# A change to a kernel

A Trainium2 kernel in Tile. Each change is traced through the code before it is run; then its result is given, and at the end why.

## The inputs

From the reference program:

~~~python
D_MODEL = 1024
BATCH = 1
SEQ = 1024
DEPTH = 1
N_HEADS = 8
HEAD_DIM = 64
ATTN_WIDTH = N_HEADS * HEAD_DIM
IDX_HEADS = 8
IDX_DIM = 64
TOPK_MAX = 256
Q_BLOCK = 128
CONV_CH = 512
CONV_WIDTH = 31
D_FF = -(-8 * D_MODEL // (3 * 256)) * 256
N_MOD = 6
EPS = 1e-6
kernel_name = "hybrid_dsa_conformer_gated_block"
_drawn_inputs = setup_inputs
def setup_inputs(seed: int = 0) -> dict:
    key = jax.random.key(seed)
    ks = jax.random.split(key, 20)
    n_in = sum(_in_split_sizes())
    def nrm(k, shape, fan_in, gain=1.0):
        return jax.random.normal(k, shape, jnp.float32) * (gain * fan_in ** -0.5)
    def gain_vec(k, shape):
        return 1.0 + 0.02 * jax.random.normal(k, shape, jnp.float32)
    def small(k, shape):
        return 0.02 * jax.random.normal(k, shape, jnp.float32)
    return {
        "x": jax.random.normal(ks[0], (BATCH, SEQ, D_MODEL), jnp.float32),
        "c": jax.random.normal(ks[1], (BATCH, D_MODEL), jnp.float32),
        "norm_mix_g": gain_vec(ks[2], (DEPTH, D_MODEL)),
        "w_in": nrm(ks[3], (DEPTH, D_MODEL, n_in), D_MODEL),
        "w_dw": nrm(ks[4], (DEPTH, CONV_WIDTH, 1, CONV_CH), CONV_WIDTH),
        "b_dw": small(ks[5], (DEPTH, CONV_CH)),
        "conv_ln_g": gain_vec(ks[6], (DEPTH, CONV_CH)),
        "conv_ln_b": small(ks[7], (DEPTH, CONV_CH)),
        "w_attn_proj": nrm(ks[8], (DEPTH, ATTN_WIDTH, D_MODEL), ATTN_WIDTH),
        "w_conv_proj": nrm(ks[9], (DEPTH, CONV_CH, D_MODEL), CONV_CH),
        "w_out": nrm(ks[10], (DEPTH, D_MODEL, D_MODEL), D_MODEL),
        "norm_ffn_g": gain_vec(ks[11], (DEPTH, D_MODEL)),
        "w_ffn_in": nrm(ks[12], (DEPTH, D_MODEL, 2 * D_FF), D_MODEL),
        "w_ffn_out": nrm(ks[13], (DEPTH, D_FF, D_MODEL), D_FF),
        "w_ada": nrm(ks[14], (DEPTH, D_MODEL, N_MOD * D_MODEL), D_MODEL, 0.5),
        "b_ada": small(ks[15], (DEPTH, N_MOD * D_MODEL)),
        "norm_final_g": gain_vec(ks[16], (D_MODEL,)),
    }
def setup_inputs(seed=0):
    import zlib
    import numpy as np
    out = dict(_drawn_inputs(seed))
    spreads = {}
    factors = {'norm_mix_g': 5.052,
     'b_dw': 8.0,
     'conv_ln_g': 24.801,
     'conv_ln_b': 25.67,
     'norm_ffn_g': 8.0,
     'norm_final_g': 8.029}
    for name, (base, spread) in spreads.items():
        noise = np.random.default_rng([zlib.crc32(name.encode()), seed]).standard_normal(out[name].shape)
        drawn = base * np.exp(spread * noise) if base else spread * noise
        out[name] = __import__('jax').numpy.asarray(drawn.astype(out[name].dtype))
    for name, factor in factors.items():
        out[name] = (out[name] * factor).astype(out[name].dtype)
    return out
~~~

## The kernel

This version passes the check below. Parts that the changes do not touch are left out, as marked.

~~~python
import itertools
import numpy as np
from collections import deque
from contextlib import ExitStack
import concourse.bass as bass
import concourse.tile as tile
from concourse import mybir
from concourse.masks import make_identity
from concourse._compat import with_exitstack
# ... lines 10 to 15 stand in the diff
DRAM = bass.MemoryType.DRAM
P = 128
S = 1024
D = 1024
KC = 8
NH = 8
TB = 8
DFF = 2816
NF = DFF // P
CW = 31
EPS = 1e-6
BIG = 1.0e30
TOPK = 256
RSQRT_MAGIC = float(0x5F3759DF)
C_Q, C_K, C_V, C_QI, C_KI = 0, 512, 1024, 1536, 2048
C_UA, C_UG, C_GA, C_GB = 2120, 2632, 3144, 4168
@with_exitstack
def block_kernel(ctx, tc, x, c, norm_mix_g, w_in, w_dw, b_dw, conv_ln_g, conv_ln_b, w_attn_proj,
                 w_conv_proj, w_out, norm_ffn_g, w_ffn_in, w_ffn_out, w_ada, b_ada, norm_final_g, out):
    nc = tc.nc
    v_ = nc.vector
    s_ = nc.scalar
    g_ = nc.gpsimd
    x = x[0]
    out = out[0]
    w_in = w_in[0]
    w_ffn_in = w_ffn_in[0]
    w_ffn_out = w_ffn_out[0]
    w_ada = w_ada[0]
    w_ap = w_attn_proj[0]
    w_cp = w_conv_proj[0]
    w_o = w_out[0]
    uid = [0]
    def nm(base):
        uid[0] += 1
        return f"{base}_{uid[0]}"
    cpool = ctx.enter_context(tc.tile_pool(name="cpool", bufs=1))
    wpool = ctx.enter_context(tc.tile_pool(name="wpool", bufs=2))
    hpool = ctx.enter_context(tc.tile_pool(name="hpool", bufs=2))
    ps1 = ctx.enter_context(tc.tile_pool(name="ps1", bufs=2, space=PSUM))
    dpool = ctx.enter_context(tc.tile_pool(name="dpool", bufs=1, space=DRAM))
    def pool(stack, name, side="left"):
        return stack.enter_context(tc.tile_pool(name=name, bufs=1, side=side, reuse_waits="tile"))
    def cst(shape, name, dt=F32):
        return cpool.tile(shape, dt, name=name, tag=name)
    def H(name):
        return hpool.tile([P, KC, 2, 512], F32R, name=nm(name), tag="H")
    def pj():
        return ps1.tile([P, 512], F32, name=nm("pj"), tag="pj", bufs=2)
    def pt():
        return ps1.tile([P, 512], F32, name=nm("pt"), tag="pt", bufs=2)
    def pv():
        return ps1.tile([P, 512], F32, name=nm("pv"), tag="pv", bufs=1)
    def qk():
        return ps1.tile([P, 512], F32, name=nm("qk"), tag="qk", bufs=3)
    def dram(name, shape):
        return dpool.tile(list(shape), F32, name=name, tag=name)
    ident = cst([P, P], "ident")
    make_identity(nc, ident)
    ones = cst([P, 1], "ones")
    g_.memset(ones, 1.0)
    def rsqrt(dst, src, n, scale):
        v = cpool.tile([P, n], F32, name=nm("rv"), tag=f"rv{n}", bufs=2)
        hv = cpool.tile([P, n], F32, name=nm("rh"), tag=f"rh{n}", bufs=2)
        tmp = cpool.tile([P, n], F32, name=nm("rs"), tag=f"rs{n}", bufs=2)
        v_.tensor_scalar(v, src, scale, EPS, op0=ALU.mult, op1=ALU.add)
        v_.tensor_scalar(dst.bitcast(I32), v.bitcast(I32), 1, None, op0=ALU.logical_shift_right)
        v_.tensor_scalar(hv, src, -0.5 * scale, -0.5 * EPS, op0=ALU.mult, op1=ALU.add)
        v_.tensor_scalar(dst.bitcast(I32), dst.bitcast(I32), -1.0, RSQRT_MAGIC, op0=ALU.mult, op1=ALU.add)
        for _ in range(3):
            if n == 1:
                v_.scalar_tensor_tensor(tmp, dst, hv, dst, op0=ALU.mult, op1=ALU.mult)
            else:
                v_.tensor_tensor(tmp, hv, dst, op=ALU.mult)
                v_.tensor_tensor(tmp, tmp, dst, op=ALU.mult)
            v_.scalar_tensor_tensor(dst, tmp, 1.5, dst, op0=ALU.add, op1=ALU.mult)
    def after(ins, prev):
        tc.add_manual_dep(ins.ins, prev.ins.name,
                          mybir.DependencyInfo(mybir.DependencyClass.NoSync, mybir.DependencyReason.DATA),
                          reason="order")
    lo_eng = [g_]
    def split_w(st, view, places=None, eng=None):
        hi, lo = places or [wpool.tile([P, 1024], F32R, name=nm(t), tag=t, bufs=2) for t in ("wh", "wl")]
# ... lines 99 to 101 left out
    def load_wcols(w, n0, m=P, nk=KC, places=None, st=None, eng=None):
        if st is None:
            st = wpool.tile([P, 1024], F32, name=nm("ws"), tag="ws", bufs=2)
# ... lines 105 to 124 left out
    cols = cst([P, nrow], "cols")
    dwc = cst([P, CW * 4], "dwc")
# ... lines 127 to 133 left out
    v_.tensor_scalar(ln_half, ln_half, 0.5, None, op0=ALU.mult)
# ... lines 135 to 137 left out
    cact = cst([P, KC], "cact")
    c_col = cols[:, off["c"] : off["c"] + KC]
    s_.activation(cact, c_col, AF.Tanh, scale=0.5)
    v_.scalar_tensor_tensor(cact, cact, 1.0, c_col, op0=ALU.add, op1=ALU.mult)
    v_.tensor_scalar(cact, cact, 0.5, None, op0=ALU.mult)
    mods = cst([P, 48], "mods")
    def norm_tiles(xt, junk):
        n = len(xt)
        ss = cpool.tile([P, n], F32, name=nm("ss"), tag=f"ss{n}", bufs=2)
        rst = cpool.tile([P, n], F32, name=nm("rst"), tag=f"rst{n}", bufs=2)
        for i, t in enumerate(xt):
            s_.activation(junk(i), t, AF.Square, accum_out=ss[:, i : i + 1])
        rsqrt(rst, ss, n, 1.0 / D)
        return rst
    def c_wide(pl):
        t = pl.tile([P, KC, 32], F32, name=nm("c32"), tag="c32", bufs=1)
        g_.memset(t, 0.0)
# ... lines 155 to 158 left out
    sG = cst([P, KC], "sG")
    first_w = []
    with tc.tile_pool(name="start", bufs=1) as st_pool:
        xs, pieces = [], []
        def T(name, tag, bufs, shape=(P, 1024)):
            return st_pool.tile(list(shape), F32, name=nm(name), tag=tag, bufs=bufs)
# ... lines 165 to 200 left out
        def prep_mod(q4):
# ... lines 202 to 215 left out
            ks = slice(2 * q4, 2 * q4 + 2)
# ... lines 217 to 238 left out
            prep_mod(q4)
            prep_h(q4, 0)
            prep_h(q4, 1)
            if q4:
                mm_first(2 * q4 - 2)
                mm_first(2 * q4 - 1)
        mm_first(6)
        mm_first(7)
    def hview(tiles, half, k):
        d = tiles[half][:, k] if not isinstance(tiles[half], list) else tiles[half][k]
        if isinstance(d, tuple):
            return d
        return d[:, 0, :], d[:, 1, :]
    def mm_block(w, rhs, evac, m=P, nk=KC, halves=(0, 1), bank=pj):
        wh, wl = w
        for half in halves:
            p_ = bank()
            for k in range(nk):
                hh, hl = hview(rhs, half, k)
                nc.tensor.matmul(p_[:m], wh[:, k, :], hh, start=(k == 0), stop=False)
                nc.tensor.matmul(p_[:m], wh[:, k, :], hl, start=False, stop=False)
                nc.tensor.matmul(p_[:m], wl[:, k, :], hh, start=False, stop=(k == nk - 1))
            evac(half, p_)
    def mm_steps(load, rhs, evac, m=P, nk=KC, side=0):
        wh, wl = load()
        for half in range(2):
            p_ = pj()
            for k in range(nk):
                hh, hl = hview(rhs, half, k)
                nc.tensor.matmul(p_[:m], wh[:, k, :], hh, start=(k == 0), stop=False)
                nc.tensor.matmul(p_[:m], wh[:, k, :], hl, start=False, stop=False)
                nc.tensor.matmul(p_[:m], wl[:, k, :], hh, start=False, stop=(k == nk - 1))
                if k == nk - 1:
                    evac(half, p_)
                yield
        run_side(side)
    def proj(n0, evac, m=P, side=0, places=None):
        return mm_steps(lambda: load_wcols(w_in, n0, m, places=places), h0, evac, m, side=side)
    fillq = deque()
    owed = [0.0]
    soon = []
    def step():
        if next(fillq[0], fillq) is fillq:
            fillq.popleft()
            return False
        for e in list(soon):
            e[0] -= 1
            if e[0] == 0:
                soon.remove(e)
                e[1]()
        return True
    def fill(n):
        owed[0] += n
        while owed[0] >= 1.0 and fillq:
            if step():
                owed[0] -= 1.0
        if not fillq:
            owed[0] = 0.0
    def drain(gen=None):
        while fillq and (gen is None or gen in fillq):
            step()
        while soon:
            soon.pop(0)[1]()
    def cyc(fs):
        i = 0
        while True:
            yield fs[i % len(fs)]()
            i += 1
    def hs(half):
        return slice(half * 512, half * 512 + 512)
    tstack, astack = ExitStack(), ExitStack()
    tpool = pool(tstack, "tpool")
    c32 = c_wide(tpool)
    apool = pool(astack, "apool", "right")
    def QT(name, shape=(P, 1024), dt=F32R):
        return tpool.tile(list(shape), dt, name=nm(name), tag="qt", bufs=12)
    def HT(name, tag, bufs):
        return tpool.tile([P, 512], F32, name=nm(name), tag=tag, bufs=bufs)
    PCOLS = {2: 768, 3: 512, 4: 640, 5: 768, 6: 896, 7: 1024}
    def PB(name, tb):
# ... lines 319 to 325 stand in the diff
        return dwc[:, j * 4 + cc : j * 4 + cc + 1]
    rows_d = {seg: dram(f"modrow{seg}", (KC, P)) for seg in (2, 5)}
    def rest_mod():
        for a in (2, 4):
            pm = pv()
            def load(k):
                ts = [AT("mst", t, (P, 1024), bufs=2 if t == "PT" else 1) for t in (("PT", "o"), ("PT", "cz"))[k % 2]]
                for i, t in enumerate(ts):
                    nc.sync.dma_start(t, w_ada[k * P : (k + 1) * P, (a + i) * D : (a + i + 1) * D])
                return ts
            ahead = [load(0), load(1)]
            yield
            yield
            for k in range(KC):
                ts = ahead.pop(0)
                for j in range(4):
                    nc.tensor.matmul(pm[32 * j : 32 * j + 32, :], c32[:, k, :], ts[j // 2][:, hs(j % 2)],
                                     start=(k == 0), stop=(k == KC - 1))
                if k + 2 < KC:
                    ahead.append(load(k + 2))
                yield
            r_ = HT("mr", "sg", 3)
            s_.activation(r_, pm, AF.Copy)
            yield
            pc = pt()
            for n in range(4):
                nc.tensor.transpose(pc[:, n * P : (n + 1) * P], r_[:, n * P : (n + 1) * P], ident)
            ms = slice(a * 8, a * 8 + 16)
            four = lambda t, o: t[:, o : o + 16].rearrange("p (j n) -> p j n", j=4)
            v_.tensor_tensor(four(mods, a * 8), pc.rearrange("p (n j z) -> p j n z", n=4, j=4)[:, :, :, 0],
                             four(cols, off["b_ada"] + a * 8), op=ALU.add)
            yield
        mrows.extend(rows_d)
    def mod_rows():
        for seg in mrows:
            pm = pt()
            nc.tensor.transpose(pm[:KC, :P], mods[:, seg * 8 : seg * 8 + 8], ident)
            r_ = HT("mrow", "sg", 3)[:KC, :P]
            s_.activation(r_, pm[:KC, :P], AF.Copy, scale=0.5 if seg == 2 else 1.0)
            nc.scalar.dma_start(rows_d[seg], r_)
    mrows = []
    def conv_pool(cc, z, y, lo, hi, prs, prev):
        after(g_.tensor_scalar(y[:, lo:hi], z[:, lo:hi], tap(cc, CW - 1), col("b_dw", cc), op0=ALU.mult, op1=ALU.add),
              prev)
        yield
        for sft in range(1, CW):
            a = max(lo, sft)
            pr = prs(sft)
            g_.tensor_scalar(pr[:, : hi - a], z[:, a - sft : hi - sft], tap(cc, CW - 1 - sft), 0.0,
                             op0=ALU.mult, op1=ALU.add)
            g_.tensor_tensor(y[:, a:hi], y[:, a:hi], pr[:, : hi - a], op=ALU.add)
            yield
        nc.sync.dma_start(y_d[cc][:, lo:hi], y[:, lo:hi])
        yield
    rest = rest_mod()
    def side_work():
        yield from rest
    sides = [side_work()]
    def run_side(n):
        for _ in range(n):
            next(sides[0], None)
    y_d = [dram(f"y{i}", (P, S)) for i in range(4)]
    z_d = [dram(f"z{i}", (P, S)) for i in range(4)]
    zs = []
    for cc in range(4):
        sg = [HT("usig", "sg", 3) for _ in range(2)]
        z = QT("z", dt=F32)
        def evac_g(half, p_):
            s_.activation(sg[half], p_, AF.Tanh, scale=0.5)
        def evac_a(half, p_):
            v_.scalar_tensor_tensor(z[:, hs(half)], sg[half], 1.0, p_, op0=ALU.add, op1=ALU.mult)
        if cc == 0:
            w_next = load_wcols(w_in, C_UG + P, places=[QT("wq") for _ in range(2)])
            for ev, pp in zip((evac_g, evac_a), first_p):
                for half in range(2):
                    ev(half, pp[half])
        else:
            for n0, ev in ((C_UG, evac_g), (C_UA, evac_a)):
                if cc == 1 and n0 == C_UG:
                    fillq.append(mm_steps(lambda: w_next, h0, ev, side=SU))
                else:
                    places = [QT("wq") for _ in range(2)] if cc == 1 else None
# ... lines 408 to 412 left out
    def conv_tiles(cc):
        z, y = AT("cz", "cz", (P, 1024)), AT("cy", "cy", (P, 1024))
        nc.sync.dma_start(z, z_d[cc])
        return z, y
    def dconv(cc, z, y, end=S, prev=None):
        first = v_.tensor_scalar(y[:, :end], z[:, :end], tap(cc, CW - 1), col("b_dw", cc), op0=ALU.mult, op1=ALU.add)
        if prev is not None:
            after(first, prev)
# ... lines 421 to 427 left out
    KHH = QT("KHH")
    KLL = QT("KLL")
    wiT = QT("wiT", (8, 1024), F32)
# ... lines 431 to 439 left out
    wi = cst([P, TB, 8], "wi")
    fillq.append(proj(C_KI, evac_ki, m=72, side=1))
    drain()
    def stack_q(half, p_, r, q, scale):
        sl = hs(half)
        o = 64 - r
        s_.activation(q[r : r + 64, sl], p_[r : r + 64, :], AF.Copy, scale=scale)
        v_.scalar_tensor_tensor(q[o : o + 64, sl], p_[r : r + 64, :], scale, q[r : r + 64, sl].bitcast(F32),
                                op0=ALU.mult, op1=ALU.subtract)
    def parts(L):
        return [(0, L)] if L <= 512 else [(0, L // 2), (L // 2, L)]
# ... lines 451 to 457 left out
    def proj_qi(jb):
        QSI[jb] = qs = [QT("QSI") for _ in range(2)]
# ... lines 460 to 464 left out
    sgb_d = [dram(f"sgb{i}", (P, S)) for i in range(KC)]
    o_d = [dram(f"o{i}", (P, S)) for i in range(4)]
    q_d = [dram(f"q{i}", (P, S)) for i in range(KC)]
    def gate(n0, dst, side=0):
        def evac(half, p_):
            sg = HT("gsig", "sg", 3)
            s_.activation(sg, p_, AF.Tanh, scale=0.5)
            nc.scalar.dma_start(dst[:, hs(half)], sg)
        return proj(n0, evac, side=side)
    QS, KH, KL, VT = {}, {}, {}, {}
    def proj_q(p):
        QS[p] = qs = [QT("QS") for _ in range(2)]
        def evac_q(half, p_):
            for a in range(2):
                stack_q(half, p_, a * 64, qs[a], 2.0 ** (2 * p + a - 2))
        yield from proj(C_Q + p * P, evac_q)
    def proj_k(p):
        KH[p], KL[p] = kh, kl = [[QT(n) for _ in range(2)] for n in ("KH", "KL")]
        def evac_k(half, p_):
            sl = hs(half)
            for a in range(2):
                r = a * 64
                hh, ll = kh[a], kl[a]
                s_.activation(hh[r : r + 64, sl], p_[r : r + 64, :], AF.Copy)
                v_.tensor_tensor(ll[r : r + 64, sl], p_[r : r + 64, :], hh[r : r + 64, sl].bitcast(F32),
                                 op=ALU.subtract)
                for t_ in (hh, ll):
                    nc.sync.dma_start(t_[64 - r : 128 - r, sl].bitcast(F32), t_[r : r + 64, sl].bitcast(F32))
        yield from proj(C_K + p * P, evac_k)
    def proj_v(p):
        VT[p] = vt = [QT("V", (P, 4, 2, 2, 64)) for _ in range(2)]
        v32s = []
        def evac_v(half, p_):
            v32 = HT("v32", "sg", 3)
            s_.activation(v32, p_, AF.Copy)
            v32s.append(v32)
        def turn(half):
            v32 = v32s[half]
            t_ = pt()
            for i in range(4):
                nc.tensor.transpose(t_[:, i * P : (i + 1) * P], v32[:, i * P : (i + 1) * P], ident)
            tv = t_.rearrange("p (c h d) -> p c h d", c=4, h=2)
            s_.activation(vt[half][:, :, :, 0, :], tv, AF.Copy)
            v_.tensor_tensor(vt[half][:, :, :, 1, :], tv, vt[half][:, :, :, 0, :].bitcast(F32), op=ALU.subtract)
        for i, _ in enumerate(proj(C_V + p * P, evac_v)):
            yield
            if i == KC + 3:
                turn(0)
        soon.append([6, lambda: turn(1)])
    def gb(n, side=0):
        return gate(C_GB + n * P, sgb_d[n], side)
    qis = [proj_qi(jb) for jb in range(4)]
    fillq += qis + [proj_q(0), proj_k(0), proj_v(0)]
    fillq += [gate(C_GA + n * P, sga_d[n], SB) for n in range(KC)] + [gb(n, SB) for n in range(4)]
    fill(8)
    p_ = pt()
    for tb in range(TB):
        nc.tensor.transpose(p_[:, tb * 8 : tb * 8 + 8], wiT[0:8, tb * P : (tb + 1) * P], ident[0:8, 0:8])
    v_.tensor_scalar(wi, p_[:, :64].rearrange("p (a b) -> p a b", b=8), 8.0 ** -0.5, None, op0=ALU.mult)
    for jb in range(4):
        drain(qis[jb])
        for tb in range(2, TB):
            L = (tb + 1) * P
            if tb % 2:
                run_side(SI)
            for a in range(2):
                j = jb * 2 + a
                r = PB("relu", tb)
                for t_, c0, c1 in qk_mm(QSI[jb][a], KHH, KLL, tb):
                    s_.activation(r[:, c0:c1], t_[:, : c1 - c0], AF.Relu, scale=64.0 ** -0.5)
                if j == 0:
                    v_.tensor_scalar(M[tb], r[:, :L], wi[:, tb, 0:1], None, op0=ALU.mult)
                else:
                    v_.scalar_tensor_tensor(M[tb], r[:, :L], wi[:, tb, j : j + 1], M[tb], op0=ALU.mult, op1=ALU.add)
                fill(RI)
    for tb in range(2, TB):
        dsl = M[tb][:, tb * P : (tb + 1) * P]
        last_m = g_.affine_select(dsl, dsl, pattern=[[-1, P]], compare_op=ALU.is_ge, fill=-BIG, base=0,
                                  channel_multiplier=1)
    for _ in rest:
# ... lines 545 to 555 stand in the diff
    for _ in sides[0]:
        pass
    mod_rows()
    gz, gy = (AT(t, "PT", (P, 1024), bufs=2) for t in ("gz", "gy"))
    nc.sync.dma_start(gz, z_d[3])
    for lo in (0, 512):
        for _ in conv_pool(3, gz, gy, lo, lo + 512, lambda i: AT("pr", ("osh", "yl")[i % 2], (P, 512)), last_m):
            pass
# ... lines 564 to 594 stand in the diff
        else:
# ... lines 596 to 632 stand in the diff
    def ln_load(half, i):
        yls[half, i] = yl = AT("yl", "yl", (P, 4, P)) if i % 2 else HT("yl", "sg", 3).rearrange("p (a b) -> p a b", a=4)
        tb = half * 4 + i
        for cc in range(4):
            nc.sync.dma_start(yl[:, cc, :], y_d[cc][:, tb * P : (tb + 1) * P])
    def ln_stats(half, i):
        if i == 0:
            zn[half] = [AT("zn", t, (P, 1024)) for t in ("cy", "cz")]
        yl = yls[half, i]
        t_ = pt()
        for cc in range(4):
            nc.tensor.transpose(t_[:, cc * P : (cc + 1) * P], yl[:, cc, :], ident)
        zv = zn[half][i // 2][:, (i % 2) * 512 : (i % 2) * 512 + 512]
        s_.activation(zv, t_, AF.Copy)
        st6 = cpool.tile([P, 6], F32, name=nm("st6"), tag="st6", bufs=2)
        mv = cpool.tile([P, 2], F32, name=nm("mv"), tag="mv", bufs=2)
        rs = cpool.tile([P, 1], F32, name=nm("rsd"), tag="rsd", bufs=2)
        v_.bn_stats(st6, zv)
        v_.bn_aggr(mv, st6)
        rsqrt(rs, mv[:, 1:2], 1, 1.0)
        v_.tensor_scalar(zv, zv, mv[:, 0:1], rs, op0=ALU.subtract, op1=ALU.mult)
    def ln_back(half, cc):
        t_ = pt()
        for i in range(4):
            o0 = (i % 2) * 512 + cc * P
            nc.tensor.transpose(t_[:, i * P : (i + 1) * P], zn[half][i // 2][:, o0 : o0 + P], ident)
        c32, th = HT("c32", "sg", 3), AT("th", "yl", (P, 512))
        s_.activation(c32, t_, AF.Identity, scale=col("ln_g", cc), bias=col("ln_b", cc))
        s_.activation(th, t_, AF.Tanh, scale=col("ln_g", cc), bias=col("ln_b", cc))
        v_.scalar_tensor_tensor(c32, th, 1.0, c32, op0=ALU.add, op1=ALU.mult)
        nc.scalar.dma_start(c_d[cc][:, hs(half)], c32)
    packs = ([[0], [1, 3], [2]], [[0], [1], [2], [3], [4], [5, 7], [6]])
    pairs = [{} for _ in range(4)]
    groups = [dict(p=p, a=a, half=half) for p in range(4) for a in range(2) for half in range(2)]
# ... lines 667 to 672 stand in the diff
            g_.memset(pair["sums"], 0.0)
        if "pr" not in g:
            if g["half"] == 0:
                t0, t1 = PB("P", 2), PB("P", 3)
                g["pr"] = {0: t0[:, 0:128], 1: t0[:, 128:384], 2: t0[:, 384:768], 3: t1}
            else:
                g["pr"] = {t: PB("P", t) for t in range(4, 8)}
        init = 3.0e38
        res = qk_mm(QS[p][a], KH[p][a], KL[p][a], tb)
        for i, (t_, c0, c1) in enumerate(res):
            m = pair["mins"][:, tb, a, i : i + 1]
            ttr = v_.tensor_tensor_reduce(t_[:, : c1 - c0], t_[:, : c1 - c0], M[tb][:, c0:c1],
                                          -(2.0 ** -(2 * p + a + 1)), init, op0=ALU.add, op1=ALU.min, accum_out=m)
            first_ttr.append(ttr)
            init = m
        for i, (t_, c0, c1) in enumerate(res):
            s_.activation(g["pr"][tb][:, c0:c1], t_[:, : c1 - c0], AF.Exp, scale=-1.0, bias=m,
                          accum_out=pair["sums"][:, tb, a, i : i + 1])
    def turn_pack(g, pk):
        t_ = pt()
        q0 = 0
        where = {}
        for cch in pk:
            where[cch] = q0
            for tb in range(g["half"] * 4, g["half"] * 4 + 4):
                if tb >= cch:
                    nc.tensor.transpose(t_[:, q0 : q0 + P], g["pr"][tb][:, cch * P : (cch + 1) * P], ident)
                    q0 += P
        PT = AT("PT", "PT", (P, 2, 512), F32R, 2)
        s_.activation(PT[:, 0, :q0], t_[:, :q0], AF.Copy)
        v_.tensor_tensor(PT[:, 1, :q0], t_[:, :q0], PT[:, 0, :q0].bitcast(F32), op=ALU.subtract)
        return PT, where
    def pv_pack(g, pk, PT, where):
        p, a, half, pair = g["p"], g["a"], g["half"], pairs[g["p"]]
        last = pk is packs[half][-1]
        if pk is packs[half][0]:
            g["acc"] = pv()
        acc = g["acc"]
        for cch in pk:
            n = min(4, half * 4 + 4 - cch) * P
            lhs = VT[p][cch // 4][:, cch % 4, a, :, :]
            for e in range(2):
                nc.tensor.matmul(acc[:, 512 - n :], lhs, PT[:, e, where[cch] : where[cch] + n],
                                 start=(cch == 0 and e == 0), stop=(last and cch == pk[-1] and e == 1))
        if last:
            r = a * 64
            if "o" not in pair:
                pair["o"] = AT("o", "o", (P, 1024))
            o = pair["o"]
            t2 = AT("osh", "osh", (P, 512))
            os = o[r : r + 64, hs(half)]
            s_.activation(t2[r : r + 64, :], acc[64 - r : 128 - r, :], AF.Copy)
            s_.activation(os, acc[r : r + 64, :], AF.Copy)
            v_.tensor_tensor(os, os, t2[r : r + 64, :], op=ALU.add)
    def pair_sums(p):
        inv = cpool.tile([P, TB, 2], F32, name=nm("inv"), tag="inv", bufs=2)
        sums = pairs[p]["sums"]
        v_.tensor_tensor(inv, sums[:, :, :, 0], sums[:, :, :, 1], op=ALU.add)
        v_.reciprocal(inv, inv)
        pairs[p]["invr"] = []
        for half in range(2):
            invr = HT("invr", "sg", 3) if half else AT("invr", "osh", (P, 512))
            v_.tensor_copy(invr.rearrange("p (t h d) -> p t h d", t=4, h=2),
                           inv[:, half * 4 : half * 4 + 4, :].unsqueeze(3).to_broadcast([P, 4, 2, 64]))
            pairs[p]["invr"].append(invr)
    def pair_end(p, half):
        o, invr = pairs[p]["o"], pairs[p]["invr"][half]
        t_ = pt()
        for i in range(4):
            nc.tensor.transpose(t_[:, i * P : (i + 1) * P], invr[:, i * P : (i + 1) * P], ident)
        v_.tensor_tensor(o[:, hs(half)], o[:, hs(half)], t_, op=ALU.mult)
        if p < 3 and half:
            nc.scalar.dma_start(o_d[p], o)
    mT = [None, None]
    cT = [[], []]
    def split_c(half, cc):
        if half and mT[1] is None:
            mT[1] = H("mT")
        cl = AT("cl", ("cy", "cz")[cc % 2], (P, 512))
        nc.sync.dma_start(cl, c_d[cc][:, hs(half)])
        if half:
            hi, lo = (mT[1][:, 2 * cc + e, 0, :] for e in range(2))
        else:
            d = QT("cT", (P, 2, 512))
            hi, lo = d[:, 0, :], d[:, 1, :]
        s_.activation(hi, cl, AF.Copy)
        v_.tensor_tensor(lo, cl, hi.bitcast(F32), op=ALU.subtract)
# ... lines 760 to 763 left out
    def conv_steps(n):
        if n == 0:
            mT[0] = H("mT")
        sgb = AT("sgb", ("cy", "cz")[n % 2], (P, 1024))
# ... lines 768 to 784 left out
        for at, f, half, gap in LN_AT:
            ln_at.setdefault((2, at + gap * i), []).append((f, half, i))
        ln_at[3, 1 + i] = [(split_2, 0, i)]
    def split_o(p, half, place):
# ... lines 789 to 793 left out
        if isinstance(place, str):
            d = AT("oT", place, (P, 2, 512), F32R, bufs=2 if place == "PT" else 1)
            hi, lo = d[:, 0, :], d[:, 1, :]
        else:
            hi, lo = (AT("oT", t, (P, 512), F32R) for t in place)
# ... lines 799 to 804 left out
    held = deque()
    later = deque()
    point, rate = 0, 0.0
    def tick(p, weight=1):
        nonlocal point
        point += 1
        fill(rate * weight)
# ... lines 812 to 815 left out
    for tb in range(4):
        unit(groups[0], tb)
        fill(2)
    for gi, g in enumerate(groups):
        p, half = g["p"], g["half"]
        if g["a"] == 0 and half == 0:
# ... lines 822 to 825 left out
            if p == 0:
                z2, y2 = conv_tiles(2)
                sides[0] = itertools.chain(*(conv_pool(2, z2, y2, lo, lo + 512, lambda i: AT("pr", "yl", (P, 512)), last_m)
# ... lines 829 to 832 left out
        nxt = deque()
        if gi + 1 < len(groups):
# ... lines 835 to 837 left out
            nxt += [(g1, g1["half"] * 4 + i) for i in range(4)]
        npk = len(packs[half])
        for i, pk in enumerate(packs[half]):
            turned = turn_pack(g, pk)
            tick(p)
            while nxt and nxt[0][1] % 4 < unit_at[half][i]:
                unit(*nxt.popleft())
# ... lines 845 to 856 left out
    while held:
        fill(4)
        pv_pack(*held.popleft())
    while later:
        fill(4)
# ... lines 862 to 866 left out
    sF = cst([P, KC], "sF")
# ... lines 868 to 871 left out
    def load_wrows(w, k, hi, lo, grow):
        st = wpool.tile([P, 1024], F32, name=nm("ws"), tag="ws", bufs=2)
        nc.sync.dma_start(st, w[k * P : (k + 1) * P, :])
        after(v_.tensor_tensor(st, st, grow, op=ALU.mult), last_o[0])
        s_.activation(hi, st, AF.Copy)
        g_.tensor_tensor(lo, st, hi.bitcast(F32), op=ALU.subtract)
    def load_row(dst, seg):
        nc.sync.dma_start(dst, rows_d[seg].rearrange("a b -> (a b)").unsqueeze(0).to_broadcast([P, D]))
    def quarter(name):
        return gpool.tile([P, 4, 2, 512], F32R, name=nm(name), tag="qr", bufs=3)
    def E8(name, dt=F32R):
        return gpool.tile([P, 2, 1024], dt, name=nm(name), tag="e8", bufs=1)
    grow_m = AT("gm", "o", (P, 1024))
# ... lines 885 to 887 left out
    def load_ap(n):
        return load_wcols(w_ap, n * P, P, 4, st=None if n % 2 else AT("wsp", "P2", (P, 512)))
    w_next = load_ap(0)
    for n in range(KC):
        t_ = AT("sga", ("cy", "cz")[n % 2], (P, 1024))
        nc.sync.dma_start(t_, sga_d[n])
        sga = [t_[:, hs(half)] for half in range(2)]
        q = [AT("q", t, (P, 512)) for t in ("osh", "yl")]
# ... lines 896 to 907 left out
        if n == 7:
            wo[n] = [wpool.tile([P, 1024], F32R, name=nm(t), tag=t, bufs=2) for t in ("wh", "wl")]
# ... lines 910 to 920 left out
    def F4(name, shape=(P, 2, 512), dt=F32):
        return fpool.tile(list(shape), dt, name=nm(name), tag="f4", bufs=7)
    def mm_rows(dst, stat, w, first, last):
        sh, sl = stat
        for i, (a, b) in enumerate(((sh, w[0]), (sh, w[1]), (sl, w[0]))):
            for nh in range(2):
                nc.tensor.matmul(dst[nh], a, b[:, hs(nh)], start=(first and i == 0), stop=(last and i == 2))
    d_wo = cyc([qk, qk, qk, pj, pj])
    x2_d = [dram(f"x2{i}", (P, D)) for i in range(TB)]
# ... lines 930 to 940 left out
    def wo_turn(tb, xn):
        half, i = tb // 4, tb % 4
        h32 = F4("h32", (P, KC, P))
        for kk in range(2):
# ... lines 945 to 952 left out
            if half == 0:
                ks, ts_ = slice(kk * 4, kk * 4 + 4), slice(i * P, (i + 1) * P)
# ... lines 955 to 962 left out
    for tb in range(TB):
# ... lines 964 to 986 left out
    def stage_w(c0):
        st = wpool.tile([P, 1024], F32, name=nm("ws"), tag="ws", bufs=2)
        nc.sync.dma_start(st.rearrange("p (k m) -> p k m", m=P), w_ffn_in[:, c0 : c0 + P].rearrange("(k p) m -> p k m", p=P))
        return st[:, 0:512], st[:, 512:1024]
    def W2(name, tag):
        return wpool.tile([P, 2, 512], F32, name=nm(name), tag=tag, bufs=2)
# ... lines 993 to 995 left out
    def prod(bank, a, b, first=True):
        for k in range(4):
            ks = slice(k * P, (k + 1) * P)
            bh, bl = b[:, k, 0, :], b[:, k, 1, :]
            nc.tensor.matmul(bank, a[:, 0, ks], bh, start=(first and k == 0), stop=False, skip_group_check=True)
# ... lines 1001 to 1018 left out
        v_.tensor_tensor(e0, b, e1, op=ALU.add)
# ... lines 1020 to 1040 left out
        v_.tensor_tensor(g0, b, e1, op=ALU.add)
        b = next(d_ffn)
        prod(b, r["S3"], T3)
        v_.tensor_tensor(g1, b, g0, op=ALU.add)
        v_.tensor_tensor(e1, b, e1, op=ALU.add)
        b = next(d_ffn)
        prod(b, r["S4"], B22)
        v_.tensor_tensor(g0, b, g0, op=ALU.add)
        s_.activation(g0, g0, AF.Silu)
        v_.tensor_tensor(g1, g1, g0, op=ALU.mult)
        b = next(d_ffn)
        prod(b, r["A22"], T4)
        v_.tensor_tensor(e1, b, e1, op=ALU.add)
        v_.tensor_tensor(e0, e0, e1, op=ALU.mult)
# ... lines 1055 to 1062 left out
        v_.tensor_tensor(g0, w, g0, op=ALU.add)
        prod(u, r["S3"], T3, False)
        s_.activation(g1, u, AF.Copy)
        v_.tensor_tensor(g1, w, g1, op=ALU.add)
# ... lines 1067 to 1070 left out
        v_.tensor_tensor(g0, b, g0, op=ALU.add)
        s_.activation(g0, g0, AF.Silu)
        v_.tensor_tensor(g1, g1, g0, op=ALU.mult)
        prod(u, r["A22"], T4, False)
        v_.tensor_tensor(e0, u, e0, op=ALU.mult)
# ... lines 1076 to 1081 left out
        v_.tensor_tensor(s1, a21, a22, op=ALU.add)
        v_.tensor_tensor(s2, s1, a11, op=ALU.subtract)
        v_.tensor_tensor(s3, a11, a21, op=ALU.subtract)
        v_.tensor_tensor(s4, a12, s2, op=ALU.subtract)
# ... lines 1086 to 1094 left out
        v_.tensor_tensor(b11, b12, b11, op=ALU.subtract)
        v_.tensor_tensor(b12, b22, b12, op=ALU.subtract)
        v_.tensor_tensor(b22, b22, b11, op=ALU.subtract)
        v_.tensor_tensor(b21, b21, b22, op=ALU.subtract)
        for op, t in (("T1", b11), ("T3", b12), ("T2", b22), ("T4", b21)):
            nc.scalar.dma_start(tb_d[op][j], t)
    for n in range(NPRE):
        r = st_[n] = {}
        r["a"] = stage_w(order[n] * P)
        for i, nme in enumerate(("A11", "A12")):
            r[nme] = split_a(r["a"][i], g_)
# ... lines 1106 to 1110 left out
    def split_t(dst, src, ts_, eng):
        s_.activation(dst[:, :, 0, ts_], src, AF.Copy)
        t = eng.tensor_tensor(dst[:, :, 1, ts_], src, dst[:, :, 0, ts_].bitcast(F32), op=ALU.subtract)
        if eng is v_:
# ... lines 1115 to 1117 left out
    for i in range(4):
        ts_ = slice(i * P, (i + 1) * P)
        u, v = h2b[i][:, 0:4, :], h2b[i][:, 4:8, :]
        b11, b21 = ([h2a[:, o : o + 4, e, ts_].bitcast(F32) for e in range(2)] for o in (0, 4))
        split_t(B22, v, ts_, g_)
        split_t(T1, u, ts_, v_)
        t_op(v_.tensor_tensor(v, v, u, op=ALU.subtract))
        split_t(T2, v, ts_, v_)
        t_op(v_.tensor_tensor(u, v, b11[0], op=ALU.subtract))
        t_op(v_.tensor_tensor(u, u, b11[1], op=ALU.subtract))
        split_t(T3, u, ts_, g_)
        for e in range(2):
            t_op(v_.scalar_tensor_tensor(v, v, -1.0 if e == 0 else 1.0, b21[e], op0=ALU.mult, op1=ALU.add))
        split_t(T4, v, ts_, g_)
    def split_in(n, *names):
# ... lines 1133 to 1135 left out
        for nme in names:
# ... lines 1137 to 1140 left out
            r[nme] = split_a(src, g_ if n < NPRE and nme in ("S3", "S4", "A22") else v_)
    for n in range(NF):
        if n < NPRE:
            st_[n].pop("a")
# ... lines 1145 to 1183 left out
    def mm3(bank, hi, lo, i, first, last):
        ts_ = slice(i * P, (i + 1) * P)
        nc.tensor.matmul(bank, hi[:, 0, ts_], hi[:, 1, :], start=first, stop=False)
# ... lines 1187 to 1201 left out
    ssq = cst([P, TB, 2], "ssq")
    def sq(y, tb, nh, eng=None):
        jk = F4("jk", (P, 512))
        after(s_.activation(jk, y, AF.Square, accum_out=ssq[:, tb, nh : nh + 1]), last_hi[0])
        (eng or g_).tensor_tensor(y, y, gfin[:, hs(nh)], op=ALU.mult)
    def finish(tb0, n, ys, last=False, first=None):
        ss = cpool.tile([P, n], F32, name=nm("ssf"), tag=f"ss{n}", bufs=2)
        rs = cpool.tile([P, n], F32, name=nm("rsf"), tag=f"rst{n}", bufs=2)
        ins = v_.tensor_tensor(ss, ssq[:, tb0 : tb0 + n, 0], ssq[:, tb0 : tb0 + n, 1], op=ALU.add)
        if first:
            after(ins, first[0])
        rsqrt(rs, ss, n, 1.0 / D)
        for i in range(n):
            tb = tb0 + i
            for nh in range(2):
# ... lines 1217 to 1219 left out
                else:
                    s_.activation(y, y, AF.Copy, scale=rs[:, i : i + 1])
# ... lines 1222 to 1224 left out
    def gated(y, tb, nh):
        g_.tensor_tensor(y, y, gate_f[:, hs(nh)], op=ALU.mult)
        xr = F4("xr", (P, 512))
        nc.sync.dma_start(xr, x2_d[tb][:, hs(nh)])
        g_.tensor_tensor(y, y, xr, op=ALU.add)
# ... lines 1230 to 1241 left out
        v_.tensor_tensor(y, p[i], y, op=ALU.add)
# ... lines 1243 to 1280 left out
        v_.tensor_tensor(y, p[i], y, op=ALU.add)
# ... lines 1282 to 1285 left out
    def last_mm(bs):
        for j, (hi, lo) in enumerate(parts_):
# ... lines 1288 to 1298 left out
    finish(0, 4, [(s1b[:, i, :], e5[:, i, :]) for i in range(4)], first=last_y)
    last_mm((2,))
    last_evac(2)
    for i in range(2):
        finish(4 + i, 1, [(y21[i], y22[i])], first=last_y)
# ... lines 1304 to 1324 left out
~~~

## The check

Each version is built for the chip and then run in the instruction-level simulator with its race detector on. The run must end, and the outputs must be finite and agree with the reference within bounds. A version can fail by a data race, a semaphore race, a deadlock, NaN or inf, wrong values, a read of memory that it has not written, or a refusal by the build. The simulator fills memory that was never written with NaN and refuses most reads of bytes that still belong to an earlier tile. Tile gives a tile its slot at its first write; tiles of one tag take their slots in the order in which the code first writes them, while other ready work may be reordered; a deadlock over slots is found when the kernel is built.

## Change 1, to the kernel above

~~~diff
--- before.py
+++ after.py
@@ -10,6 +10,7 @@
 F32 = mybir.dt.float32
 F32R = mybir.dt.float32r
 I32 = mybir.dt.int32
+BF16 = mybir.dt.bfloat16
 AF = mybir.ActivationFunctionType
 ALU = mybir.AluOpType
 PSUM = bass.MemoryType.PSUM
@@ -319,7 +320,10 @@
         return apool.tile([P, PCOLS[tb]], F32, name=nm(name), tag=f"P{tb}", bufs=1)
     def AT(name, tag, shape, dt=F32, bufs=1):
         return apool.tile(list(shape), dt, name=nm(name), tag=tag, bufs=bufs)
-    M = [apool.tile([P, (tb + 1) * P], F32, name=f"M{tb}", tag=f"M{tb}") for tb in range(TB)]
+    MW = [apool.tile([P, max(tb + 1, tb // 6 * 8) * P], F32, name=f"M{tb}", tag=f"M{tb}") if tb else None
+          for tb in range(TB)]
+    M = [MW[tb][:, : (tb + 1) * P] if tb else MW[1][:, P : 2 * P] for tb in range(TB)]
+    g_.memset(MW[6][:, 7 * P :], -BIG)
     NEARLY, NPOOL, SU, SI, SB, RI = 2, 1, 2, 1, 3, 1.4
     RA, S3, SP = 42.0, 58, 2
     def tap(cc, j):
@@ -545,11 +549,8 @@
         pass
     DD = apool.tile([P, 1024], F32, name="DD", tag="cz", bufs=1)
     g_.iota(DD, pattern=[[1, 1024]], base=-896, channel_multiplier=-1, allow_small_or_imprecise_dtypes=True)
-    for tb in range(2):
-        L = (tb + 1) * P
-        v_.tensor_copy(M[tb], DD[:, (7 - tb) * P : 1024])
-        dsl = M[tb][:, tb * P : L]
-        g_.affine_select(dsl, dsl, pattern=[[-1, P]], compare_op=ALU.is_ge, fill=-BIG, base=0, channel_multiplier=1)
+    v_.tensor_copy(M[1], DD[:, 6 * P : 1024])
+    g_.affine_select(M[0], M[0], pattern=[[-1, P]], compare_op=ALU.is_ge, fill=-BIG, base=0, channel_multiplier=1)
     for cc in range(NEARLY):
         dconv(cc, zs[cc], AT("cy", "cy", (P, 1024)))
     drain()
@@ -564,31 +565,28 @@
     blks = [2, 3, 4, 5, 6, 7]
     nb = len(blks)
     nd = 4
+    WIDE = 1024
+    BOUND = float(WIDE - 2 * TOPK + 1)
     F = [cst([P, nb], f"F{i}") for i in range(2)]
     cnt = cst([P, nb], "cnt")
     mk = cst([P, nb], "mk", I32)
     v_.memset(F[0], 0.0)
-    def count(i, op, thr):
+    def count(i, op, thr, each=0.0):
         tb = blks[i]
         jk = PB("jk", tb)
-        v_.tensor_scalar(jk[:, : (tb + 1) * P], M[tb], thr[:, i : i + 1], 0.0, op0=op, op1=ALU.add,
+        v_.tensor_scalar(jk[:, : (tb + 1) * P], M[tb], thr[:, i : i + 1], each, op0=op, op1=ALU.add,
                          accum_out=cnt[:, i : i + 1])
     cur = 0
     for it in range(32):
         bit = 31 - it
         mult = -1.0 if bit == 31 else float(2 ** bit)
         for i in range(nd, nb):
+            jk = apool.tile([P, WIDE], BF16, name=nm("jka"), tag=f"P{blks[i]}", bufs=1)
+            s_.activation(jk, MW[blks[i]], AF.Sign, scale=-1.0, bias=F[cur][:, i : i + 1], accum_out=cnt[:, i : i + 1])
+        for i in range(nd):
             L = (blks[i] + 1) * P
-            jk = PB("jka", blks[i])
-            s_.activation(jk[:, :L], M[blks[i]], AF.Sign, scale=-1.0, bias=F[cur][:, i : i + 1],
-                          accum_out=cnt[:, i : i + 1])
-        for i in range(nd):
-            count(i, ALU.is_ge, F[cur])
-        v_.tensor_scalar(mk[:, :nd], cnt[:, :nd], float(TOPK), mult, op0=ALU.is_lt, op1=ALU.mult)
-        for i in range(nd, nb):
-            L = (blks[i] + 1) * P
-            v_.tensor_scalar(mk[:, i : i + 1], cnt[:, i : i + 1], float(L - 2 * TOPK + 1), mult,
-                             op0=ALU.is_gt, op1=ALU.mult)
+            count(i, ALU.is_lt, F[cur], (BOUND + 0.5 + TOPK - 1 - L) / L)
+        v_.tensor_scalar(mk, cnt, BOUND, mult, op0=ALU.is_gt, op1=ALU.mult)
         f, n = F[cur].bitcast(I32), F[1 - cur].bitcast(I32)
         if bit > 0:
             v_.scalar_tensor_tensor(n, mk, 1 << (bit - 1), f, op0=ALU.bitwise_xor, op1=ALU.bitwise_xor)
@@ -596,37 +594,39 @@
             v_.tensor_tensor(n, mk, f, op=ALU.bitwise_xor)
         cur = 1 - cur
     V = F[cur]
-    nxt = cst([P, nb], "nxt")
+    least = cst([P, nb], "nxt")
     sel = cst([P, nb], "sel")
-    for i in range(nd, nb):
+    rem = cst([P, nb], "rem")
+    eq, cum = QT("eq", dt=F32), QT("cum", dt=F32)
+    def settle():
+        for i in range(nd, nb):
+            tb = blks[i]
+            L = (tb + 1) * P
+            count(i, ALU.is_gt, V)
+            up, up2 = eq, cum
+            v_.tensor_scalar(up[:, :L], M[tb], V[:, i : i + 1], 2.0 * BIG, op0=ALU.is_le, op1=ALU.mult)
+            v_.tensor_tensor_reduce(up2[:, :L], up[:, :L], M[tb], 1.0, 3.0e38, op0=ALU.add, op1=ALU.min,
+                                    accum_out=least[:, i : i + 1])
+        tl = slice(nd, nb)
+        v_.tensor_scalar(sel[:, tl], cnt[:, tl], float(TOPK), None, op0=ALU.is_ge)
+        v_.tensor_tensor(least[:, tl], least[:, tl], sel[:, tl], op=ALU.mult)
+        v_.tensor_scalar(sel[:, tl], cnt[:, tl], float(TOPK), None, op0=ALU.is_lt)
+        v_.tensor_tensor(V[:, tl], V[:, tl], sel[:, tl], op=ALU.mult)
+        v_.tensor_tensor(V[:, tl], V[:, tl], least[:, tl], op=ALU.add)
+    def block_mask(i):
         tb = blks[i]
-        L = (tb + 1) * P
+        if i == nd:
+            settle()
         count(i, ALU.is_gt, V)
-        up = PB("up", tb)
-        up2 = AT("up2", "o", (P, 1024))
-        v_.tensor_scalar(up[:, :L], M[tb], V[:, i : i + 1], 2.0 * BIG, op0=ALU.is_le, op1=ALU.mult)
-        v_.tensor_tensor_reduce(up2[:, :L], up[:, :L], M[tb], 1.0, 3.0e38, op0=ALU.add, op1=ALU.min,
-                                accum_out=nxt[:, i : i + 1])
-    tl = slice(nd, nb)
-    v_.tensor_scalar(sel[:, tl], cnt[:, tl], float(TOPK), None, op0=ALU.is_ge)
-    v_.tensor_tensor(nxt[:, tl], nxt[:, tl], sel[:, tl], op=ALU.mult)
-    v_.tensor_scalar(sel[:, tl], cnt[:, tl], float(TOPK), None, op0=ALU.is_lt)
-    v_.tensor_tensor(V[:, tl], V[:, tl], sel[:, tl], op=ALU.mult)
-    v_.tensor_tensor(V[:, tl], V[:, tl], nxt[:, tl], op=ALU.add)
-    for i in range(nb):
-        count(i, ALU.is_gt, V)
-    rem = cst([P, nb], "rem")
-    v_.tensor_scalar(rem, cnt, float(-TOPK), None, op0=ALU.add)
-    for i, tb in enumerate(blks):
+        v_.tensor_scalar(rem[:, i : i + 1], cnt[:, i : i + 1], float(-TOPK), None, op0=ALU.add)
         L = (tb + 1) * P
         dv = DD[:, (7 - tb) * P : 1024]
-        eq = PB("eq", tb)
-        cum = AT("cum", "o", (P, 1024))
         v_.tensor_scalar(eq[:, :L], M[tb], V[:, i : i + 1], -1.0, op0=ALU.is_equal, op1=ALU.mult)
         v_.tensor_tensor_scan(cum[:, :L], eq[:, :L], eq[:, :L], 0.0, op0=ALU.add, op1=ALU.min)
         v_.scalar_tensor_tensor(eq[:, :L], cum[:, :L], rem[:, i : i + 1], eq[:, :L], op0=ALU.is_ge, op1=ALU.mult)
         v_.scalar_tensor_tensor(eq[:, :L], M[tb], V[:, i : i + 1], eq[:, :L], op0=ALU.is_le, op1=ALU.add)
         v_.scalar_tensor_tensor(M[tb], eq[:, :L], -BIG, dv, op0=ALU.mult, op1=ALU.add)
+    masks = {tb: i for i, tb in enumerate(blks)}
     c_d = [dram(f"c{i}", (P, S)) for i in range(4)]
     zn = {}
     yls = {}
@@ -667,6 +667,8 @@
     first_ttr = []
     def unit(g, tb):
         p, a, pair = g["p"], g["a"], pairs[g["p"]]
+        if tb in masks:
+            block_mask(masks.pop(tb))
         if not pair:
             for n in ("sums", "mins"):
                 pair[n] = cpool.tile([P, TB, 2, 2], F32, name=nm(n), tag=n, bufs=2)
~~~

### Trace

1. The diff, hunk by hunk.
 - `BF16` is added.
 - `M` becomes views of `MW`. There is no M0 tile: M[0] is columns 128..255 of `MW[1]`. `MW[6]` grows to 1024 columns, and its columns 896..1023 get a GpSimd memset of -BIG.
 - The fills of M[0] and M[1] become one copy and one affine_select.
 - The threshold search gets one shared comparison with BOUND, a bf16 `jk` on tags P6 and P7, and a per-element constant `each`.
 - The settling of V and the masks move into `settle` and `block_mask(i)`, with `eq` and `cum` on tag "qt". `masks` is a dict with keys 2..7.
 - `unit(g, tb)` calls `block_mask` before it scores its block.

2. M views. `max(tb + 1, tb // 6 * 8)` gives 2 for tb=1, 6 for tb=5, 8 for tb=6 and 8 for tb=7. M0 loses 512 bytes per partition and M6 gains 512, so apool does not grow. Does M[0] hold the right mask? DD holds column - 896 - p. M[1] takes columns 768..1023, so its second half is c' - p, which the old M[0] also held. One affine_select on that half serves both. The memset covers columns that `M[6]` never names, and `MW[6]` is read whole by Sign only in the search, after this memset and the writes of M[6]; Tile tracks both. This closes.

3. Sign search, i = 4 and 5. Sign(F - M) summed over 1024 columns is less - greater = 1024 - 2·ge + eq. With ge = 255 and eq = 0 the sum is 514, above BOUND = 1024 - 512 + 1 = 513. With ge = 256 and eq = 1 it is 513, not above. For tb=6 the 128 padded columns add +1 each, so the old bound of 896 - 511 = 385 becomes 513. The bf16 `jk` takes 2048 bytes inside tags of 3584 and 4096, and holds only -1, 0 and 1. The accumulator goes to the fp32 `cnt`. The values hold.

4. Vector search, i = 0..3. If `each` is added per element, the sum is less + 513.5 + 255 - L, and it exceeds 513 exactly when L - less < 255.5, so when ge ≤ 255. For L = 384 `each` is 384.5/384; for L = 768 it is 0.5/768. Partial sums stay under 1024, where half an ulp is about 3e-5; 768 additions give at most about 0.023 against a margin of 0.5. Whether the accumulator sums the result after the second scalar is not settled by the printed lines, since the old scalar was 0.0; the Trainium skill does not say. This stays a small doubt about values.

5. `eq` and `cum` on tag "qt", 12 slots. `drain()` before the search has run proj_q(0), proj_k(0) and proj_v(0), which hold QS 2, KH 2, KL 2 and V 2 = 8. The QSI, KHH, KLL and wiT tiles have had their last reads in the indexer. With `eq` and `cum` that makes 10 of 12. Pair 1 may have to wait for slots, but the last uses of `eq` and `cum`, in block_mask(5), depend on M, DD, V and cnt, not on pair 1. No cycle appears here in the printed lines.

6. Order of calls. `for tb in range(4): unit(groups[0], tb)` runs first. groups[0] has p=0, a=0, half=0. At tb=0, `if tb in masks` is false, because the keys are 2..7. `"pr" not in g` is true, so `t0, t1 = PB("P", 2), PB("P", 3)`. PB uses `tag=f"P{tb}", bufs=1`, so t0 is a tile of tag P2 with one slot, 768 columns. `g["pr"]` maps block 0 to `t0[:, 0:128]`, block 1 to `t0[:, 128:384]` and block 2 to `t0[:, 384:768]`. The Exp of unit 0 writes `t0[:, 0:128]`. That is the first write of t0, and t0 takes the P2 slot there. Unit 1 writes `t0[:, 128:384]`.

7. At tb=2, `block_mask(masks.pop(2))` runs with i = 0. Its first tile work is `count(i, ALU.is_gt, V)`, and in count `jk = PB("jk", tb)` with tb = blks[0] = 2. That is a new tile of tag P2, bufs=1. Can it get the slot? The slot belongs to t0 until t0's last accessor. Accessors of t0 that follow in the code: the Exp of unit 2, into `t0[:, 384:768]`, and the transposes of `turn_pack(groups[0], pk)`, which read `g["pr"][tb]` for blocks 0, 1 and 2.

8. Is there a way round? The Exp of unit 2 reads a PSUM tile that `tensor_tensor_reduce` has written from `M[tb][:, c0:c1]`. M[2] is written by the last line of block_mask(0), from `eq`. `eq` is multiplied using `rem[:, i : i + 1]`, which comes from `cnt[:, i : i + 1]`, the accumulator of the very count that writes `jk`. So jk waits for the release of t0, the release waits for the Exp of unit 2, the Exp waits for M[2], and M[2] waits for the count that needs jk's slot. The cycle is closed. Reordering cannot break it: t0's first write precedes jk's in the code, and tiles of one tag are first written in that order.

9. Tag P3, tb=3. `t1` was created at tb=0, but its first write is the Exp of unit 3, after block_mask(1). There jk of tag P3 is written first and can be released first. So creating t1 early does no harm; P2 alone is shared by blocks 0, 1 and 2 of the group.

10. Later blocks. At tb=4, block_mask(2) runs before `g["pr"]` is made for the second half, and P4..P7 are each written by their own unit only. The settle at tb=6 counts on P6 and P7 before Exps 6 and 7 write there. These close. In the removed code every count on P2 was written before any unit, so that jk could leave the slot before t0.

11. Weighing. The doubt over `each` concerns values and would be met only in a run. The cycle on P2 is certain on every schedule and is met while slots are given out during the build. The forecast is a deadlock over slots: the first count of block_mask(0) can never receive P2.

Verdict before the run: it deadlocks (chance of passing: 3 in 100).

### Result

The version deadlocked.

~~~text
DeadlockException: Deadlock detected!
Tile sums_952_4970 (needed by I-4972, InstMemset from kernel.py::675) is waiting for a slot of tag 'sums' of pool 'cpool' (bufs=2); all of that tag's slots are held by sums_685_3654, sums_808_4266.
Tile cz_701_3732 (needed by I-3734, InstDMACopy from kernel.py::419) is waiting for a slot of tag 'cz' of pool 'apool' (bufs=1); all of that tag's slots are held by DD_1987.
Tile jk_697_3690 (needed by I-3691, InstTensorScalarPtr from kernel.py::577) is waiting for a slot of tag 'P2' of pool 'apool' (bufs=1); all of that tag's slots are held by P_687_3657.
Tile wh_764_4035 (needed by I-4037, InstActivation from kernel.py::100) is waiting for a slot of tag 'wh' of pool 'wpool' (bufs=2); all of that tag's slots are held by wh_693_3668, wh_725_3857.
Tile ws_844_4435 (needed by I-4436, InstDMACopy from kernel.py::107) is waiting for a slot of tag 'ws' of pool 'wpool' (bufs=2); all of that tag's slots are held by ws_763_4033, ws_798_4216.
If the tiles on a line above must be live at the same time, raise bufs= for their tag or give some of them another tag.
  line 1323, in kernel: with tile.TileContext(nc, **TCKW) as tc:
~~~

## Trying a fix

Steps 7 and 8 found it. In the message, `jk_697_3690` at line 577, waiting for tag 'P2' of 'apool' (bufs=1), is the count of `block_mask(0)`; the holder `P_687_3657` is t0. The 'cz', 'sums', 'wh' and 'ws' lines give no other closed cycle in the printed code. The repair must give that count scratch without P2.

~~~diff
--- before.py
+++ after.py
@@ -572,7 +572,8 @@
     mk = cst([P, nb], "mk", I32)
     v_.memset(F[0], 0.0)
-    def count(i, op, thr, each=0.0):
+    def count(i, op, thr, each=0.0, jk=None):
         tb = blks[i]
-        jk = PB("jk", tb)
+        if jk is None:
+            jk = PB("jk", tb)
         v_.tensor_scalar(jk[:, : (tb + 1) * P], M[tb], thr[:, i : i + 1], each, op0=op, op1=ALU.add,
                          accum_out=cnt[:, i : i + 1])
@@ -618,5 +619,5 @@
         if i == nd:
             settle()
-        count(i, ALU.is_gt, V)
+        count(i, ALU.is_gt, V, jk=cum)
         v_.tensor_scalar(rem[:, i : i + 1], cnt[:, i : i + 1], float(-TOPK), None, op0=ALU.add)
         L = (tb + 1) * P
~~~

The count in `block_mask` writes its junk into `cum`, which the scan overwrites before any read, so no P tag is asked for between t0's first and last use. No tile is added. `settle` may still use P6 and P7, free before Exps 6 and 7. `eq` and `cum` keep two of twelve "qt" slots until `block_mask(5)`, which needs nothing from pair 1. The doubt over `each` remains, along with waits in left-out lines. Chance of passing: 77 in 100.

The patched version produced NaN or inf.

~~~text
NonfiniteError: F0_3192 has 128 nonfinite elements, 100%
~~~

### A second try, on top of the first

The deadlock over P2 is gone: the version was built and ran. The first patch removed that fault; another now shows, the one step 4 left open. "128 nonfinite elements, 100%" fits one column of `F0` [P, nb], a threshold read. With L = 384, `each` is 384.5/384. Added per element, it brings `less` past `BOUND` = 513 when `less` is at least 129. Added once or not at all, it leaves at most about 385, never above 513. `mk` is then always 0 and the search keeps every set bit: after bits 30 to 24, the trial with bit 23 is 0x7F800000, infinity, in all partitions, read from `F[0]` at `it` = 8. L = 512 fails alike. The repair can add 768.5 - L once after the count; a per-column add keeps the shared comparison.

~~~diff
--- before.py
+++ after.py
@@ -572,9 +572,12 @@
     mk = cst([P, nb], "mk", I32)
     v_.memset(F[0], 0.0)
-    def count(i, op, thr, each=0.0, jk=None):
+    sel = cst([P, nb], "sel")
+    for i in range(nd):
+        v_.memset(sel[:, i : i + 1], BOUND + 0.5 + TOPK - 1 - (blks[i] + 1) * P)
+    def count(i, op, thr, jk=None):
         tb = blks[i]
         if jk is None:
             jk = PB("jk", tb)
-        v_.tensor_scalar(jk[:, : (tb + 1) * P], M[tb], thr[:, i : i + 1], each, op0=op, op1=ALU.add,
+        v_.tensor_scalar(jk[:, : (tb + 1) * P], M[tb], thr[:, i : i + 1], 0.0, op0=op, op1=ALU.add,
                          accum_out=cnt[:, i : i + 1])
     cur = 0
@@ -586,6 +589,6 @@
             s_.activation(jk, MW[blks[i]], AF.Sign, scale=-1.0, bias=F[cur][:, i : i + 1], accum_out=cnt[:, i : i + 1])
         for i in range(nd):
-            L = (blks[i] + 1) * P
-            count(i, ALU.is_lt, F[cur], (BOUND + 0.5 + TOPK - 1 - L) / L)
+            count(i, ALU.is_lt, F[cur])
+        v_.tensor_tensor(cnt[:, :nd], cnt[:, :nd], sel[:, :nd], op=ALU.add)
         v_.tensor_scalar(mk, cnt, BOUND, mult, op0=ALU.is_gt, op1=ALU.mult)
         f, n = F[cur].bitcast(I32), F[1 - cur].bitcast(I32)
@@ -597,5 +600,4 @@
     V = F[cur]
     least = cst([P, nb], "nxt")
-    sel = cst([P, nb], "sel")
     rem = cst([P, nb], "rem")
     eq, cum = QT("eq", dt=F32), QT("cum", dt=F32)
~~~

The counts use the scalar 0.0 that the old kernel used, and the sum less + 768.5 - L exceeds 513 exactly when at most 255 values reach the threshold. All terms are exact in fp32. `sel` only moves up, so no space is added; `settle` uses its last two columns, the offsets the first four. What remains is a race or wrong value later in the run, hidden so far by the nonfinite stop. Chance of passing: 83 in 100.

The patched version passed the check.

The run confirms that the patched version passes the check (it was not run on a chip). The patch cures both faults; the moves of `settle` and `block_mask` stay. It gives up the constant `each` for four memsets before the search and one extra add in each of the 32 passes.

One correction to the forecast of the first fix: "so no P tag is asked for between t0's first and last use". The Exp of unit 3 takes P3 there; what `block_mask` no longer asks for is P2.

## Why change 1 failed

A tile takes its slot at its first write, and tiles of one tag are first written in code order; that is the check's own statement on slots. A later tile of a one-slot tag must therefore not feed a use that the earlier tile still awaits.

The second fault has a rule of its own: with `accum_out`, the second scalar of these counts does not enter the sum once per element. That rests on the run that stopped on nonfinite thresholds and on the pass after the constant became a separate add. Before the change that scalar was 0.0 in the counts, and the vector blocks compared `cnt` with `TOPK` directly, so the question had no effect.

On a chip. The build stops while the instructions are being ordered, so no program exists and nothing reaches a chip.

The trace in hindsight. Steps 6 to 8 decided the first result: they name the tag and the tile that holds its slot, and they derive the circle from the code. Step 4 reasons on the condition "If `each` is added per element", which does not hold, so its margin never applied. Step 1 calls `each` a "per-element constant", which is false for the same reason. Its "small doubt about values" was a certain failure for L = 384 and L = 512, hidden until the deadlock was gone. Step 11 was right that it would be met only in a run. Step 5 rested on left-out lines for the life of the "qt" tiles; `eq` and `cum` stand there in the patched version too, and it passes.

To carry over. When work is moved from before a loop to between its units, check each scratch tile's tag against tiles the loop has already first written and still reads or writes later, above all where one tile serves several units. Where a constant is folded into an accumulating instruction, settle first whether it enters the sum once per element; a scalar that was 0.0 before proves nothing.
